# A change to a kernel

A Trainium2 kernel in Tile. Each change is traced through the code before it is run; then its result is given, and at the end why.

## The inputs

From the reference program:

~~~python
D_MODEL = 1024
BATCH = 1
SEQ = 512
DEPTH = 2
DEC_BATCH = 8
DEC_SEQ = 4
PAST_LEN = 2048
PAGE_SIZE = 128
HEAD_DIM = 64
SWA_Q_HEADS = 8
SWA_KV_HEADS = 2
SWA_GROUP = SWA_Q_HEADS // SWA_KV_HEADS
WINDOW = 128
ROPE_THETA = 10000.0
GLA_HEADS = 4
GLA_DK = 64
GLA_DV = 128
GLA_LOWRANK = 16
GLA_GATE_TEMP = 16.0
GLA_CHUNK = 64
MEM_LEN = 256
XA_HEADS = 4
XA_HEAD_DIM = 128
XA_W = XA_HEADS * XA_HEAD_DIM
D_FF = 2816
EPS = 1e-6
SWA_Q_W = SWA_Q_HEADS * HEAD_DIM
SWA_KV_W = SWA_KV_HEADS * HEAD_DIM
GLA_K_W = GLA_HEADS * GLA_DK
GLA_V_W = GLA_HEADS * GLA_DV
MIX_W = SWA_Q_W + GLA_V_W
_IN_WIDTHS = (SWA_Q_W, SWA_KV_W, SWA_KV_W, GLA_K_W, GLA_K_W, GLA_V_W, GLA_V_W, GLA_LOWRANK)
IN_W = sum(_IN_WIDTHS)
IN_SPLITS = tuple(int(s) for s in np.cumsum(_IN_WIDTHS)[:-1])
kernel_name = "hymba_swa_gla_macaron_memxattn_step"
~~~

The reference program's inputs, by name, type and shape:

~~~text
x_prompt: float32 [1, 512, 1024]
x_sample: float32 [8, 4, 1024]
cache_swa_k: float32 [2, 8, 128, 2, 64]
cache_swa_v: float32 [2, 8, 128, 2, 64]
state_gla: float32 [2, 8, 4, 64, 128]
cache_mem_k: float32 [2, 8, 256, 4, 128]
cache_mem_v: float32 [2, 8, 256, 4, 128]
mem_prompt: float32 [1, 256, 1024]
ffn1_norm: float32 [2, 1024]
ffn1_wg: float32 [2, 1024, 2816]
ffn1_wu: float32 [2, 1024, 2816]
ffn1_wd: float32 [2, 2816, 1024]
mix_norm: float32 [2, 1024]
w_in: float32 [2, 1024, 2320]
swa_q_norm: float32 [2, 64]
swa_k_norm: float32 [2, 64]
swa_sinks: float32 [2, 8]
gla_w_gate: float32 [2, 16, 256]
gla_b_gate: float32 [2, 256]
gla_out_norm: float32 [2, 128]
w_out: float32 [2, 1024, 1024]
xa_norm: float32 [2, 1024]
mem_norm: float32 [2, 1024]
xa_wq: float32 [2, 1024, 512]
xa_wk: float32 [2, 1024, 512]
xa_wv: float32 [2, 1024, 512]
xa_q_norm: float32 [2, 128]
xa_k_norm: float32 [2, 128]
xa_wo: float32 [2, 512, 1024]
ffn2_norm: float32 [2, 1024]
ffn2_wg: float32 [2, 1024, 2816]
ffn2_wu: float32 [2, 1024, 2816]
ffn2_wd: float32 [2, 2816, 1024]
~~~

## The kernel

This version passes the check below. Parts that the changes do not touch are left out, as marked.

~~~python
from contextlib import ExitStack
import concourse.bass as bass
import concourse.tile as tile
from concourse import mybir
from concourse._compat import with_exitstack
F32 = mybir.dt.float32
F32R = mybir.dt.float32r
U32 = mybir.dt.uint32
AF = mybir.ActivationFunctionType
ALU = mybir.AluOpType
AX = mybir.AxisListType
PSUM = bass.MemoryType.PSUM
L = 2
D = 1024
KB = 8
T = 512
NB = 8
NT = 4
S = NB * NT
N = T + S
HN = N // 2
FF = 22
CHUNKS = [2, 4, 4, 4, 4, 4]
MEM = 256
SL_GU1, SL_DN1, SL_IN, SL_OUT = 0, 44, 66, 84
SL_XK, SL_XV, SL_XQ, SL_XO = 92, 96, 100, 104
SL_GU2, SL_DN2, NSL = 108, 152, 174
C_G1, C_GM, C_GX, C_G2, C_GMEM = 0, 8, 16, 24, 32
C_QN, C_KN, C_ON, C_XQN, C_XKN, C_BG, C_SK, C_SKS, NC = 40, 41, 42, 43, 44, 45, 47, 55, 56
K_COS, K_SIN, K_RST, K_ID = 0, 544, 1088, 1632
K_MC, K_MP, K_NEG, K_SMP, K_BAT = 1760, 1888, 2016, 2144, 2464
K_SUM, K_ROW, K_HQ, K_HX, M_PRV, M_GLA, M_GLS, K_END = 2472, 2536, 2792, 2800, 2804, 2932, 3060, 3092
TOK = (0, 128, 256, 384, N - 128)
# ... lines 34 to 59 left out
):
    nc = tc.nc
    act, dve, pe, pool = nc.scalar, nc.vector, nc.tensor, nc.gpsimd
    cst = ctx.enter_context(tc.tile_pool(name="cst", bufs=1))
    bigp = ctx.enter_context(tc.tile_pool(name="big", bufs=9))
    wp = ctx.enter_context(tc.tile_pool(name="w", bufs=1))
    tp = ctx.enter_context(tc.tile_pool(name="tmp", bufs=1))
    chp = ctx.enter_context(tc.tile_pool(name="cache", bufs=3))
    lay = ctx.enter_context(tc.tile_pool(name="lay", bufs=1))
    smp = ctx.enter_context(tc.tile_pool(name="sm", bufs=4))
    pm = ctx.enter_context(tc.tile_pool(name="pm", bufs=2, space=PSUM))
    pa = ctx.enter_context(tc.tile_pool(name="pa", bufs=4, space=PSUM))
    def big(dt=F32):
        return bigp.tile([128, 4, N], dt, tag="big", name="big")
    BUFS = {"z": 3, "u": 6, "s": 4, "pt": 4, "r": 2}
    def tmp(tag, dt=F32):
        return tp.tile([128, N], dt, tag=tag, bufs=BUFS[tag], name=tag)
    def cache():
        return chp.tile([128, 1024], F32, tag="cache", name="cache")
    def psm():
        return pm.tile([128, 2, 512], F32, tag="pm", name="pm")
    def psa():
        return pa.tile([128, 512], F32, tag="pa", name="pa")
    def hv(t):
        return t.rearrange("p (a n) -> p a n", a=2)
    def load(l, i):
        raw = wp.tile([128, 1024], F32, tag="raw", bufs=3, name="raw")
        nc.sync.dma_start(out=raw, in_=wts[l, i])
        return raw
    xt = [cst.tile([128, N], F32, name=f"x{m}") for m in range(KB)]
    col = cst.tile([128, L, NC], F32, name="col")
    nc.sync.dma_start(out=col, in_=cols)
    for m in range(2):
        nc.sync.dma_start(out=xt[m], in_=x0[:, m, :])
    ready = load(0, SL_GU1)
    for m in range(2, KB):
        nc.sync.dma_start(out=xt[m], in_=x0[:, m, :])
    ready = [ready, load(0, SL_GU1 + 1)]
    kc = cst.tile([128, K_END], F32, name="kc")
    nc.sync.dma_start(out=kc, in_=consts)
    km = kc.bitcast(U32)
    eps = cst.tile([128, 1], F32, name="eps")
    dve.memset(eps, 1e-6)
    nsink = cst.tile([128, L, 9], F32, name="nsink")
    dve.tensor_scalar(out=nsink, in0=col[:, :, C_SK:C_SK + 9], scalar1=-1.0, scalar2=None, op0=ALU.mult)
    cos, sin, rst = kc[:, K_COS:K_COS + N], kc[:, K_SIN:K_SIN + N], kc[:, K_RST:K_RST + N]
    ident = kc[:, K_ID:K_ID + 128]
    ones = cst.tile([128, 128], F32, name="ones")
    pool.memset(ones, 1.0)
    sum_q, sum_x = (kc[:, K_SUM + 32 * i:K_SUM + 32 * i + 32] for i in range(2))
    sum_k, one = sum_q[:, 0:2], ones[:, 0:1]
    neg = kc[:, K_NEG:K_NEG + 128]
    qbd = cst.tile([128, NB, 32], F32, name="qbd")
    pool.memset(qbd, 0.0)
    gbd = cst.tile([128, 2, N], F32, name="gbd")
    pool.memset(gbd, 0.0)
    am = [cst.tile([128, 4, 128], F32, name=f"am{i}") for i in range(2)]
    for a in am:
        pool.memset(a, 0.0)
    ams = cst.tile([32, 4, 32], F32, name="ams")
    pool.memset(ams, 0.0)
    AHEAD = 1
    made, order = [], []
    for l in range(L):
        def ffn_order(gu, dn):
            f, d = 0, dn
            for c, n in enumerate(CHUNKS):
                order.extend((l, gu + 2 * f + i) for i in range(2 * n))
                f += n
                if c:
                    order.extend((l, d + i) for i in range(CHUNKS[c - 1]))
                    d += CHUNKS[c - 1]
            order.extend((l, d + i) for i in range(CHUNKS[-1]))
        ffn_order(SL_GU1, SL_DN1)
        order.extend((l, SL_IN + i) for i in (2, 3, 0, 1, *range(4, 18)))
        order.extend((l, SL_OUT + i) for i in (4, 5, 6, 7, 0, 1, 2, 3))
        for s in (SL_XK, SL_XQ, SL_XV, SL_XO):
            order.extend((l, s + i) for i in range(4))
        ffn_order(SL_GU2, SL_DN2)
    def weights(l, i):
        while order and len(made) <= AHEAD:
            made.append((order[0], *parts(*order.pop(0))))
        slab, hi, lo = made.pop(0)
        assert slab == (l, i)
        return hi, lo
    def parts(l, i):
        raw = ready.pop(0) if ready else load(l, i)
        hi = wp.tile([128, 1024], F32R, tag="hi", bufs=2, name="hi")
        lo = wp.tile([128, 1024], F32R, tag="lo", bufs=2, name="lo")
        act.copy(out=hi, in_=raw)
        dve.tensor_tensor(out=lo, in0=raw, in1=hi.bitcast(F32), op=ALU.subtract)
        return hi, lo
    def split(src, hi, lo):
        act.copy(out=hi, in_=src)
        dve.tensor_tensor(out=lo, in0=src, in1=hi.bitcast(F32), op=ALU.subtract)
    def product(ps, terms, first=False):
        if first:
            steps = [q for wh, wl, xh, xl in terms for q in ((wh, xh), (wh, xl), (wl, xh))]
        else:
            steps = [q for wh, _, xh, xl in terms for q in ((wh, xh), (wh, xl))]
            steps += [(wl, xh) for _, wl, xh, _ in terms]
        for i, (w, x) in enumerate(steps):
            for h in range(2):
                pe.matmul(
                    ps[:, h, :HN], w, x[:, h * HN:(h + 1) * HN], start=i == 0, stop=i == len(steps) - 1
                )
    def rows(n=5):
        return smp.tile([128, 2, n, 1], F32, tag="rows", bufs=3, name="rows")
    def by_token(ps, c, sq, cols):
        for b, t in enumerate(TOK):
            pe.matmul(ps[:, b, c:c + cols.shape[1]], sq[:, t:t + 128], cols, start=True, stop=True)
    def roots(rt, ps, inv):
        act.activation(out=rt[:, 0], in_=ps, func=AF.Sqrt, scale=inv, bias=eps)
        dve.reciprocal(out=rt[:, 0], in_=rt[:, 0])
        dve.tensor_tensor(out=rt[:, 1], in0=rt[:, 0], in1=rt[:, 0], op=ALU.mult)
    def inverse(parts, rt, inv, w, scale):
        n = rt.shape[2]
        v = smp.tile([128, 5, 8], F32, tag="inv", bufs=4, name="inv")[:, 0:n, 0:w]
        for b, ps in parts:
            e = b + ps.shape[1]
            vb = v[:, b:e]
            if len(ps.shape) == 4:
                vb = vb.rearrange("p b (j e) -> p b j e", e=ps.shape[3])
            r2 = rt[:, 1, b:e]
            if len(ps.shape) == 4:
                r2 = r2.unsqueeze(3)
            dve.tensor_tensor(out=vb, in0=ps, in1=r2.to_broadcast(list(ps.shape)), op=ALU.mult)
        act.activation(out=v, in_=v, func=AF.Sqrt, scale=inv, bias=eps)
        dve.reciprocal(out=v, in_=v)
        dve.scalar_tensor_tensor(
            out=v, in0=v, scalar=scale, in1=rt[:, 0].to_broadcast([128, n, w]), op0=ALU.mult, op1=ALU.mult
        )
        return v
    def row_sums(sqs, sel):
        comp = tmp("z")
        for s in halves():
            ps = psa()
            for j, sq in enumerate(sqs):
                pe.matmul(
                    ps[32 * j:32 * j + 32, :HN], sel, sq[:, s], start=True, stop=True, tile_position=(0, 32 * j)
                )
            act.copy(out=comp[:, s], in_=ps[:, :HN])
        out = [(0, psa().rearrange("p (b j c) -> p b j c", b=4, j=4)), (4, psa()[:, 0:128].rearrange("p (b j c) -> p b j c", b=1, j=4))]
        for b, t in enumerate(TOK):
            pe.transpose(out[b // 4][1][:, b % 4].rearrange("p j c -> p (j c)"), comp[:, t:t + 128], ident)
        return out
    def by_row(v, w, mask):
        ps = psa()[:, 0:2 * w].rearrange("p (g h) -> p g h", g=2)
        for g in range(2):
            pe.matmul(
                ps[:, g, :], kc[:, K_ROW + 128 * g:K_ROW + 128 * g + 128], v[:, 4, 0:w], start=True, stop=True
            )
        f = smp.tile([128, 2, 9], F32, tag="byrow", bufs=2, name="byrow")
        dve.tensor_tensor(
            out=f[:, :, 0:w], in0=ps, in1=kc[:, mask:mask + w].unsqueeze(1).to_broadcast([128, 2, w]), op=ALU.mult
        )
        dve.tensor_reduce(out=f[:, :, 8:9], in_=f[:, :, 0:w], axis=AX.X, op=ALU.add)
        return f[:, :, 8]
    def spread_tokens(ps, tail, v):
        for b in range(4):
            pe.transpose(ps[:, b * 128:b * 128 + 128], v[:, b].to_broadcast([128, 128]), ident)
        pe.matmul(tail, v[:, 4].to_broadcast([128, 128]), ident[:, 96:128], start=True, stop=True)
    class Normed:
        def __init__(self, g):
            self.g = g
            self.hi, self.lo = [big(F32R), big(F32R)], [big(F32R), big(F32R)]
            self.acc = tmp("u")
            self.r = tmp("r")
            self.rt = rows()
        def operands(self, m):
            g = self.g[:, m:m + 1]
            hi, lo = self.hi[m // 4][:, m % 4, :], self.lo[m // 4][:, m % 4, :]
            act.activation(out=hi, in_=xt[m], func=AF.Copy, scale=g)
            dve.scalar_tensor_tensor(
                out=lo, in0=xt[m], scalar=g, in1=hi.bitcast(F32), op0=ALU.mult, op1=ALU.subtract
            )
        def squares(self, m):
            if m == 0:
                act.activation(out=self.acc, in_=xt[m], func=AF.Square)
            else:
                sq = tmp("u")
                act.activation(out=sq, in_=xt[m], func=AF.Square)
                dve.tensor_tensor(out=self.acc, in0=self.acc, in1=sq, op=ALU.add)
            if m == KB - 1:
                ps = psa()[:, 0:5].rearrange("p (b h) -> p b h", b=5)
                by_token(ps, 0, self.acc, one)
                roots(self.rt, ps, 1.0 / D)
                r = self.rt[:, 0, :, 0:1]
                ps, tail = psa(), psa()
                spread_tokens(ps, tail[:, 0:S], r)
                act.copy(out=self.r[:, 0:T], in_=ps)
                act.copy(out=self.r[:, T:N], in_=tail[:, 0:S])
        def block(self, m):
            if m < KB - 2:
                self.operands(m)
                self.squares(m)
            else:
                self.squares(m)
                self.operands(m)
        def terms(self, hi, lo):
            out = []
            for k in range(KB):
                c = slice(k * 128, k * 128 + 128)
                out.append((hi[:, c], lo[:, c], self.hi[k // 4][:, k % 4, :], self.lo[k // 4][:, k % 4, :]))
            return out
        def scaled(self, ps, dst):
            dve.tensor_tensor(out=hv(dst), in0=ps[:, :, :HN], in1=hv(self.r), op=ALU.mult)
    def residual(ps, m, scale, nxt):
        x = xt[m]
        if scale == 1.0:
            dve.tensor_tensor(out=hv(x), in0=ps[:, :, :HN], in1=hv(x), op=ALU.add)
        else:
            dve.scalar_tensor_tensor(
                out=hv(x), in0=ps[:, :, :HN], scalar=scale, in1=hv(x), op0=ALU.mult, op1=ALU.add
            )
        if nxt is not None:
            nxt.block(m)
    def halves():
        return [slice(0, HN), slice(HN, N)]
    def taken(ps, g, dst):
        sq = tmp("u")
        act.activation(out=hv(dst), in_=ps[:, :, :HN], func=AF.Copy, scale=g)
        act.activation(out=hv(sq), in_=ps[:, :, :HN], func=AF.Square)
        return sq
    def ffn(l, nx, gu, dn, nxt, late=False, aside=None):
        def up(f, hh, hl):
            g, u = psm(), psm()
            hi, lo = weights(l, gu + 2 * f)
            if late and f == 0:
                for m in range(KB):
                    nx.squares(m)
            product(g, nx.terms(hi, lo))
            hi, lo = weights(l, gu + 2 * f + 1)
            product(u, nx.terms(hi, lo))
            t = tmp("z")
            nx.scaled(g, t)
            act.activation(out=t, in_=t, func=AF.Silu)
            v = tmp("u")
            dve.tensor_tensor(out=hv(v), in0=u[:, :, :HN], in1=hv(t), op=ALU.mult)
            dve.tensor_tensor(out=v, in0=v, in1=nx.r, op=ALU.mult)
            split(v, hh, hl)
        sl = [0]
        def down(n, hh, hl, last):
            per = 8 // n
            for q in range(KB // per):
                hi, lo = weights(l, dn + sl[0])
                sl[0] += 1
                for i in range(per):
                    ps = psm()
                    product(ps, [
                        (hi[:, (f * per + i) * 128:(f * per + i + 1) * 128],
                         lo[:, (f * per + i) * 128:(f * per + i + 1) * 128], hh[:, f, :], hl[:, f, :])
                        for f in range(n)
                    ])
                    residual(ps, q * per + i, 0.5, last)
        prev, f0 = None, 0
        for n in CHUNKS:
            hh, hl = big(F32R), big(F32R)
            for i in range(n):
                up(f0 + i, hh[:, i, :], hl[:, i, :])
            f0 += n
            if prev is not None:
                down(*prev, None)
            prev = (n, hh, hl)
            if aside is not None and f0 == 10:
                aside()
        down(*prev, nxt)
    def swa_scores(l, n, kv, qt, kt, fq):
        sink, ns = col[:, l, C_SK + 4 * kv:C_SK + 4 * kv + 4], nsink[:, l, 4 * kv:4 * kv + 4]
        q0 = n * 128
        rows = slice(64 * kv, 64 * kv + 64)
        s = tmp("s")[:, :512].rearrange("p (j k) -> p j k", j=4)
        prev = km[:, M_PRV:M_PRV + 128].unsqueeze(1).to_broadcast([128, 4, 128])
        if n == 0:
            ps = psm()[:, 0].rearrange("p (j k) -> p j k", j=4)
            for j in range(4):
                pe.matmul(ps[:, j, :], qt[rows, j, 0:128], kt[rows, 0:128], start=True, stop=True)
            act.copy(out=s, in_=ps)
            dve.copy_predicated(out=s, mask=prev, data=neg.unsqueeze(1).to_broadcast([128, 4, 128]))
        else:
            ps = psm().rearrange("p a (j k) -> p (a j) k", j=2)
            for j in range(4):
                pe.matmul(ps[:, j, :], qt[rows, j, q0:q0 + 128], kt[rows, q0 - 128:q0 + 128], start=True, stop=True)
            act.copy(out=s, in_=ps[:, :, 128:256])
            dve.copy_predicated(out=s, mask=prev, data=ps[:, :, 0:128])
        sm = smp.tile([128, 4, 4], F32, tag="sm", name="sm")
# ... lines 346 to 350 left out
        for j in range(4):
            act.activation(
                out=s[:, j, :], in_=s[:, j, :], func=AF.Exp, scale=f[:, j:j + 1], bias=nm[:, j:j + 1],
                accum_out=su[:, j:j + 1],
            )
        dve.tensor_tensor(out=es, in0=nm, in1=sink, op=ALU.add)
        act.activation(out=es, in_=es, func=AF.Exp)
        dve.tensor_tensor(out=su, in0=su, in1=es, op=ALU.add)
        dve.reciprocal(out=su, in_=su)
        dve.tensor_tensor(out=s, in0=s, in1=su.unsqueeze(2).to_broadcast([128, 4, 128]), op=ALU.mult)
# ... lines 361 to 363 left out
        out = []
        for m in (K_MC, K_MP)[:1 if n == 0 else 2]:
            out.append(tmp("pt")[:, :512])
            dve.tensor_tensor(
                out=out[-1].rearrange("p (j k) -> p j k", j=4), in0=pt,
# ... lines 369 to 371 left out
    def swa_values(n, pts, vtok, ah, al):
        o = psa()
        for kv in range(2):
            rows = slice(64 * kv, 64 * kv + 64)
            for i, p in enumerate(pts[kv]):
                pe.matmul(o[rows, :], vtok[:, n - i, rows], p, start=i == 0, stop=i == len(pts[kv]) - 1)
        q = slice(n * 128, n * 128 + 128)
        split(o.rearrange("p (j k) -> p j k", j=4), ah[:, :, q], al[:, :, q])
    def swa_sample(l, qt, kt, fq, vs, ah, al):
# ... lines 381 to 385 left out
        for kv in range(2):
            rows = slice(64 * kv, 64 * kv + 64)
            act.copy(
                out=qbd[rows, :, 16 * kv:16 * kv + 16].rearrange("p b (j t) -> p j b t", j=4),
                in_=qt[rows, :, T:N].rearrange("p j (b t) -> p j b t", t=NT),
            )
        ps = psa()[:, :320].rearrange("p (g k) -> p g k", g=2)
        for b in range(NB):
            r = slice(32 * (b % 4), 32 * (b % 4) + 32)
            pe.matmul(
                ps[r, b // 4, 0:128], qbd[:, b, :], kch[:, b * 128:b * 128 + 128], start=True, stop=True,
                tile_position=(0, 32 * (b % 4)),
            )
        for g in range(2):
# ... lines 400 to 402 left out
            )
        s = tmp("s")[:, :320].rearrange("p (g k) -> p g k", g=2)
        dve.tensor_tensor(
            out=s, in0=ps, in1=kc[:, K_SMP:K_SMP + 320].rearrange("p (g k) -> p g k", g=2), op=ALU.add
        )
        sm = smp.tile([128, 4, 4], F32, tag="sm", name="sm")
        nm, es, su = sm[:, 0, 0:2], sm[:, 1, 0:2], sm[:, 2, 0:2]
        dve.tensor_reduce(out=es, in_=s, axis=AX.X, op=ALU.max)
        dve.scalar_tensor_tensor(out=nm, in0=es, scalar=-1.0, in1=f, op0=ALU.mult, op1=ALU.mult)
        dve.tensor_scalar(out=nm, in0=nm, scalar1=nsink[:, l, 8:9], scalar2=None, op0=ALU.min)
        for g in range(2):
            act.activation(
                out=s[:, g, :], in_=s[:, g, :], func=AF.Exp, scale=f[:, g:g + 1], bias=nm[:, g:g + 1],
                accum_out=su[:, g:g + 1],
            )
        act.activation(out=es, in_=nm, func=AF.Exp, bias=col[:, l, C_SKS:C_SKS + 1])
        dve.tensor_tensor(out=su, in0=su, in1=es, op=ALU.add)
        dve.reciprocal(out=su, in_=su)
        dve.tensor_tensor(out=s, in0=s, in1=su.unsqueeze(2).to_broadcast([128, 2, 160]), op=ALU.mult)
        pt = psa()
        for g in range(2):
            pe.transpose(pt[:, g * 128:g * 128 + 128], s[:, g, 0:128], ident)
            pe.transpose(pt[0:32, 256 + g * 128:256 + g * 128 + 128], s[:, g, 128:160], ident)
        pts = tmp("pt")
        act.copy(out=pts[:, 0:256], in_=pt[:, 0:256])
        act.copy(out=pts[0:32, 256:512], in_=pt[0:32, 256:512])
        o = psa()
        pe.matmul(o[:, 0:256], vs, pts[0:32, 256:512], start=True, stop=False)
        for b in range(NB):
            pe.matmul(
                o[:, 32 * b:32 * b + 32], vch[:, b * 128:b * 128 + 128], pts[:, 32 * b:32 * b + 32],
                start=False, stop=b == NB - 1,
            )
        ov = o[:, 0:256].rearrange("p (b v j t) -> p v j b t", b=NB, v=2, j=4)
        for kv in range(2):
            rows = slice(64 * kv, 64 * kv + 64)
            split(
                ov[rows, kv],
# ... lines 441 to 443 left out
    def mixer(l, nx, nxt):
        nc.sync.dma_start(out=o_ks[l, :, 0:124, :], in_=ck[l, :, 4:128, :])
        nc.sync.dma_start(out=o_vs[l, :, 0:124, :], in_=cv[l, :, 4:128, :])
        wl = lay.tile([128, KB, 32], F32, tag="wlr", name="wlr")
        nc.sync.dma_start(out=wl, in_=wlr[l])
        wg = lay.tile([128, 256], F32, tag="w1", name="wgate")
# ... lines 450 to 453 left out
        def raw_block(i):
            hi, lo = weights(l, SL_IN + i)
            ps = psm()
            product(ps, nx.terms(hi, lo))
            return ps
        def block(i, dst):
            nx.scaled(raw_block(i), dst)
        qk = big()
        q_t, k_t = [qk[:, 0, :], qk[:, 1, :]], [qk[:, 2, :], qk[:, 3, :]]
        ktok = lay.tile([128, 4, 256], F32, tag="ktok", name="ktok")
        kst = lay.tile([32, 256], F32, tag="w1", name="kst")
        ends = lay.tile([128, 2, 16], F32, tag="ends", name="ends")
        for i in range(2):
            block(2 + i, k_t[i])
        zl = tmp("z")
        for h in range(2):
            ps = psa()
            for i in range(2):
                for g in range(4):
                    pe.matmul(
                        ps[32 * g:32 * g + 32, :HN], wl[:, 2 * g + i, :], xt[2 * g + i][:, h * HN:(h + 1) * HN],
                        start=(i == 0), stop=(i == 1), tile_position=(0, 32 * g),
                    )
            s = slice(h * HN, (h + 1) * HN)
            dve.tensor_tensor(out=zl[:, s], in0=ps[:, :HN], in1=nx.r[:, s], op=ALU.mult)
        cum = []
        for i in range(2):
            bg = col[:, l, C_BG + i:C_BG + i + 1]
            e, la = tmp("u"), tmp("z")
            for s in halves():
                ps = psa()[:, :HN]
                pe.matmul(ps, wg[:, i * 128:i * 128 + 128], zl[:, s], start=True, stop=True)
                act.activation(out=e[:, s], in_=ps, func=AF.Abs, bias=bg)
                dve.tensor_scalar(out=la[:, s], in0=ps, scalar1=bg, scalar2=0.0, op0=ALU.add, op1=ALU.min)
            act.activation(out=e, in_=e, func=AF.Exp, scale=-1.0)
            act.activation(out=e, in_=e, func=AF.Ln, bias=1.0)
            dve.tensor_tensor(out=la, in0=la, in1=e, op=ALU.subtract)
            c = lay.tile([128, N], F32, tag=f"cum{i}", name="cum")
            dve.tensor_tensor_scan(out=c, data0=rst, data1=la, initial=0.0, op0=ALU.mult, op1=ALU.add)
            cum.append(c)
        for i in range(2):
# ... lines 495 to 497 left out
        vgs = lay.tile([32, 4, 128], F32, tag="vgs", name="vgs")
        for h in range(4):
            z = tmp("z")
            block(4 + h, z)
            ps = psa()
# ... lines 503 to 508 left out
        for i in range(2):
            e = tmp("u")
            act.activation(out=e, in_=cum[i], func=AF.Exp, scale=1.0 / 16)
            dve.scalar_tensor_tensor(out=q_t[i], in0=q_t[i], scalar=0.125, in1=e, op0=ALU.mult, op1=ALU.mult)
        for i in range(2):
            e, d = tmp("u"), tmp("u")
            c = cum[i]
            cp, cs = c[:, 0:T].rearrange("p (c t) -> p c t", t=64), c[:, T:N].rearrange("p (c t) -> p c t", t=NT)
# ... lines 517 to 523 left out
            )
            act.activation(out=d, in_=d, func=AF.Exp, scale=-1.0 / 16)
            act.activation(out=ends[:, i, 0:8].unsqueeze(2), in_=cp[:, :, 63:64], func=AF.Exp, scale=1.0 / 16)
            act.activation(out=ends[:, i, 8:16].unsqueeze(2), in_=cs[:, :, NT - 1:NT], func=AF.Exp, scale=1.0 / 16)
            dve.tensor_tensor(out=d, in0=d, in1=k_t[i], op=ALU.mult)
# ... lines 529 to 539 left out
        def normed(os, c0):
            sm = smp.tile([128, 4, 4], F32, tag="sm", name="sm")
# ... lines 542 to 560 left out
        def gla_prompt(n, st):
# ... lines 562 to 573 left out
            for c in range(2):
# ... lines 575 to 583 left out
                new = smp.tile([128, 2, 128], F32, tag="state", bufs=3, name="state")
# ... lines 585 to 614 left out
        def gla_sample():
# ... lines 616 to 651 left out
            sm = smp.tile([128, 4, 4], F32, tag="sm", name="sm")
# ... lines 653 to 664 left out
        def gla_states(st0):
            osv = o_ss[l].rearrange("b (i h) d v -> (h d) b i v", i=2)
            for b in range(0, NB, 2):
                up = psa().rearrange("p (b i v) -> p b i v", b=2, i=2)
                for e in range(2):
                    kdm = smp.tile([32, 256], F32, tag="kdm", bufs=1, name="kdm")
# ... lines 671 to 688 left out
        kt = lay.tile([128, N], F32, tag="kt", name="kt")
        qt = big()
        sqs = []
        def rotated(i):
# ... lines 693 to 695 left out
            if i == 0:
# ... lines 697 to 705 left out
                pe.matmul(tail, kb[:, 4, :], ident[:, 96:128], start=True, stop=True)
            else:
                sqs.append(sq)
            t = tmp("z")
            for p in range(4):
                nc.sync.dma_start(out=t[32 * p:32 * p + 32, :], in_=dst[32 * (p ^ 1):32 * (p ^ 1) + 32, :])
            dve.tensor_tensor(out=t, in0=t, in1=sin, op=ALU.mult)
            dve.tensor_tensor(out=dst, in0=dst, in1=cos, op=ALU.mult)
            dve.tensor_tensor(out=dst, in0=dst, in1=t, op=ALU.add)
            if i == 0:
                dve.tensor_tensor(out=kt[:, 0:T], in0=kt[:, 0:T], in1=ks, op=ALU.mult)
                dve.tensor_tensor(out=kt[:, T:N], in0=kt[:, T:N], in1=tail, op=ALU.mult)
        st = None
        for i in range(5):
            rotated(i)
# ... lines 721 to 726 left out
        def gated(h):
            z = tmp("z")
            block(14 + h, z)
            act.activation(out=z, in_=z, func=AF.Silu)
            dve.tensor_tensor(out=bt[:, h, :], in0=z, in1=bt[:, h, :], op=ALU.mult)
        vt = tmp("z")
        block(13, vt)
        gated(0)
        vtok = lay.tile([128, 4, 128], F32, tag="vtok", name="vtok")
        ps = psa()
# ... lines 737 to 739 left out
        ps = psa()
        pe.transpose(ps[0:32, 0:128], vt[:, T:N], ident)
        pe.transpose(ps[0:32, 128:256], kt[:, T:N], ident)
        vks = lay.tile([32, 256], F32, tag="vks", name="vks")
# ... lines 744 to 759 left out
        def output(half, q, hh, hl, last):
            hi, lo = weights(l, SL_OUT + 4 * half + q)
            for i in range(2):
                ps = psm()
                product(ps, [
                    (hi[:, (2 * k + i) * 128:(2 * k + i + 1) * 128],
                     lo[:, (2 * k + i) * 128:(2 * k + i + 1) * 128], hh[:, k, :], hl[:, k, :])
                    for k in range(4)
                ])
                residual(ps, 2 * q + i, 1.0, last)
        def output_b(q):
            output(1, q, bh, bl, None)
        output_b(0)
        swa_sample(l, qt, kt, fq, vks[:, 0:128], ah, al)
        for q in range(1, 4):
            output_b(q)
        for q in range(4):
            output(0, q, ah, al, nxt)
    mrt = cst.tile([128, 2, 2, 1], F32, name="mrt")
    def memory_rows():
        acc = tmp("z")[:, 0:MEM]
        for q in range(2):
            mt = cache().rearrange("p (k s) -> p k s", k=4)
            nc.sync.dma_start(out=mt, in_=mem[:, 4 * q:4 * q + 4, :])
            act.activation(out=mt, in_=mt, func=AF.Square)
            a2 = acc if q == 0 else tmp("u")[:, 0:MEM]
            dve.tensor_reduce(out=a2, in_=mt.rearrange("p k s -> p s k"), axis=AX.X, op=ALU.add)
            if q:
                dve.tensor_tensor(out=acc, in0=acc, in1=a2, op=ALU.add)
        ps = psa()[:, 0:2].rearrange("p (c h) -> p c h", c=2)
        for c in range(2):
            pe.matmul(ps[:, c, :], acc[:, c * 128:c * 128 + 128], one, start=True, stop=True)
        roots(mrt, ps, 1.0 / D)
    def memory_keys(l):
# ... lines 794 to 796 left out
        mh, ml = mhl
        ps = psm()
        pk = ps.rearrange("p a (b s) -> p (a b) s", b=2)
        for q in range(2):
            mt = cache().rearrange("p (k s) -> p k s", k=4)
            nc.sync.dma_start(out=mt, in_=mem[:, 4 * q:4 * q + 4, :])
            for i in range(4):
                k = 4 * q + i
                g = col[:, l, C_GMEM + k:C_GMEM + k + 1]
                act.activation(out=mh[:, k, :], in_=mt[:, i, :], func=AF.Copy, scale=g)
                dve.scalar_tensor_tensor(
                    out=ml[:, k, :], in0=mt[:, i, :], scalar=g, in1=mh[:, k, :].bitcast(F32),
                    op0=ALU.mult, op1=ALU.subtract,
                )
                if k % 2 == 0:
                    hi, lo = weights(l, SL_XK + k // 2)
                for a in range(3):
                    st, sp = k == 0 and a == 0, k == KB - 1 and a == 2
                    w, x = (hi, hi, lo)[a], (mh, ml, mh)[a]
                    for h in range(4):
                        o = 512 * (k % 2) + 128 * h
                        pe.matmul(
                            pk[:, h, :], w[:, o:o + 128], x[:, k, :], start=st and h % 2 == 0, stop=sp and h % 2 == 1
                        )
        act.activation(out=mk, in_=pk, func=AF.Copy, scale=col[:, l, C_XKN:C_XKN + 1])
        sqs = psa()[:, 0:8].rearrange("p (c h) -> p c h", c=2)
        for h in range(4):
            sq = tmp("u")[:, 0:MEM]
            act.activation(out=sq, in_=pk[:, h, :], func=AF.Square)
            for c in range(2):
# ... lines 827 to 838 left out
    def memory_values(l, kv, mhl):
        mh, ml = mhl
        mv = kv[:, 1024:2048].rearrange("p (c w) -> p c w", c=2)
        pv = psm()
        for k in range(KB):
            if k % 2 == 0:
                hi, lo = weights(l, SL_XV + k // 2)
            o = slice(512 * (k % 2), 512 * (k % 2) + 512)
            for a in range(3):
                st, sp = k == 0 and a == 0, k == KB - 1 and a == 2
                w, x = (hi, lo, hi)[a], (mh, mh, ml)[a]
                for c in range(2):
                    pe.matmul(pv[:, c, :], x[:, k, c * 128:c * 128 + 128], w[:, o], start=st, stop=sp)
        for c in range(2):
            act.activation(out=mv[:, c, :], in_=pv[:, c, :], func=AF.Copy, scale=mrt[:, 0, c])
        nc.sync.dma_start(out=o_mv[l].rearrange("(c s) w -> s c w", c=2), in_=mv)
    XS = 128 ** -0.5
    def softmax(ps, n, dst, f):
        sm = smp.tile([128, 4, 4], F32, tag="sm", name="sm")
# ... lines 858 to 860 left out
        for e in range(n):
            act.activation(
                out=dst[e // 2][:, e % 2, :], in_=ps[:, e, :], func=AF.Exp, scale=f[:, e:e + 1], bias=nm[:, e:e + 1],
                accum_out=su[:, e:e + 1],
            )
        dve.reciprocal(out=su, in_=su)
        for i, d in enumerate(dst):
            dve.tensor_tensor(
                out=d, in0=d, in1=su[:, 2 * i:2 * i + 2].unsqueeze(2).to_broadcast([128, 2, MEM]), op=ALU.mult
            )
    def turned(s):
        pt = psa()
        for e in range(2):
            for c in range(2):
                pe.transpose(pt[:, (2 * e + c) * 128:(2 * e + c + 1) * 128], s[:, e, c * 128:c * 128 + 128], ident)
        pts = tmp("pt")[:, 0:512]
        act.copy(out=pts, in_=pt)
        return pts
    def pair():
        return tmp("s")[:, 0:512].rearrange("p (e s) -> p e s", e=2)
    def cross(l, nx, nxt):
        kv, mhl = memory_keys(l)
# ... lines 883 to 886 left out
        for h in range(4):
            hi, lo = weights(l, SL_XQ + h)
            ps = psm()
            product(ps, nx.terms(hi, lo))
            sqs.append(taken(ps, col[:, l, C_XQN:C_XQN + 1], qn[:, h, :]))
        fq = inverse([(b, t[:, :, :, 0]) for b, t in row_sums(sqs, sum_x)], nx.rt, 1.0 / 128, 4, XS)
# ... lines 893 to 897 left out
        def streamed(src, **how):
            t = big().rearrange("p a b -> p (a b)")[:, 0:2048]
            t = t.rearrange("p (b u v) -> p b u v", b=2, **how)
            nc.sync.dma_start(out=t, in_=src)
            return t
        def scores(n):
            ps = psm().rearrange("p a (e s) -> p (a e) s", e=2)
            for h in range(4):
                pe.matmul(ps[:, h, :], qn[:, h, 128 * n:128 * n + 128], mk[:, h, :], start=True, stop=True)
            dst = [pair(), pair()]
            softmax(ps, 4, dst, fq[:, n, :])
            return dst
        def values(n, dst):
            o = psa()
            for hp in range(2):
                pts = turned(dst[hp])
                for e in range(2):
                    h = 2 * hp + e
                    for c in range(2):
                        pe.matmul(
                            o[:, h * 128:h * 128 + 128], mv[:, c, h * 128:h * 128 + 128],
                            pts[:, (2 * e + c) * 128:(2 * e + c + 1) * 128], start=c == 0, stop=c == 1,
                        )
            q = slice(128 * n, 128 * n + 128)
            split(o.rearrange("p (h t) -> p h t", h=4), oh[:, :, q], ol[:, :, q])
        def sample_scores():
            ps = psa().rearrange("p (g s) -> p g s", g=2)
            for b in range(NB):
                if b % 2 == 0:
                    kt = streamed(cmk_t[l, b // 2], u=4)
                r = slice(32 * (b % 4), 32 * (b % 4) + 32)
                for h in range(4):
                    pe.matmul(
                        ps[r, b // 4, :], xbd[:, h, b, :], kt[:, b % 2, h, :], start=h == 0, stop=h == 3,
                        tile_position=(0, 32 * (b % 4)),
                    )
            ss = tmp("z")[:, 0:512].rearrange("p (e s) -> p e s", e=2)
            softmax(ps, 2, [ss], by_row(fq, 4, K_HX))
            return ss
        def sample_values(g, pts):
            o = psa()
            for e in range(4):
                b = 4 * g + e
                if b % 2 == 0:
                    vt = streamed(cmv[l, b:b + 2].rearrange("b (c s) w -> s b c w", c=2), u=2)
                r = slice(32 * e, 32 * e + 32)
                for c in range(2):
                    pe.matmul(
                        o[r, :], pts[:, (2 * g + c) * 128 + 32 * e:(2 * g + c) * 128 + 32 * e + 32],
                        vt[:, b % 2, c, :], start=c == 0, stop=c == 1, tile_position=(0, 32 * e),
                    )
            ob = tmp("s")[:, 0:512]
            act.copy(out=ob, in_=o)
            ot = psa().rearrange("p (h b c) -> p h b c", h=4, b=4)
            for h in range(4):
                pe.transpose(ot[:, h].rearrange("p b c -> p (b c)"), ob[:, h * 128:h * 128 + 128], ident)
            for h in range(4):
                d = slice(T + 16 * g, T + 16 * g + 16)
                split(
                    ot[:, h, :, 4 * h:4 * h + 4],
                    oh[:, h, d].rearrange("p (b t) -> p b t", t=NT),
                    ol[:, h, d].rearrange("p (b t) -> p b t", t=NT),
                )
        ps0 = scores(0)
        ss = sample_scores()
        oh, ol = big(F32R), big(F32R)
        ps1 = scores(1)
        values(0, ps0)
        ps2 = scores(2)
        values(1, ps1)
        pts = turned(ss)
        sample_values(0, pts)
        ps3 = scores(3)
        values(2, ps2)
        sample_values(1, pts)
        values(3, ps3)
        for q in range(4):
            hi, lo = weights(l, SL_XO + q)
            for i in range(2):
                ps = psm()
                product(ps, [
                    (hi[:, (2 * k + i) * 128:(2 * k + i + 1) * 128],
                     lo[:, (2 * k + i) * 128:(2 * k + i + 1) * 128], oh[:, k, :], ol[:, k, :])
                    for k in range(4)
                ])
                residual(ps, 2 * q + i, 1.0, nxt)
    nx = Normed(col[:, 0, C_G1:C_G1 + KB])
    for m in range(KB):
        nx.operands(m)
    for l in range(L):
        nm = Normed(col[:, l, C_GM:C_GM + KB])
        ffn(l, nx, SL_GU1, SL_DN1, nm, late=l == 0, aside=memory_rows if l == 0 else None)
        nq = Normed(col[:, l, C_GX:C_GX + KB])
        mixer(l, nm, nq)
        n2 = Normed(col[:, l, C_G2:C_G2 + KB])
        cross(l, nq, n2)
        nx = Normed(col[:, l + 1, C_G1:C_G1 + KB]) if l + 1 < L else None
        ffn(l, n2, SL_GU2, SL_DN2, nx)
    for m in range(KB):
        nc.sync.dma_start(out=o_x[:, m, :], in_=xt[m])
_OUTS = [
    (128, KB, N), (L, 128, 128), (L, 128, 128), (L, 4, 64, 128), (L, 128, 4, MEM), (L, MEM, 512),
    (L, NB, 128, 128), (L, NB, 128, 128), (L, NB, 4, 64, 128),
]
def _constants(np):
    half = 32
    inv = (10000.0 ** (-np.arange(half) / half)).astype(np.float32)
    pos = np.concatenate([np.arange(T), np.tile(2048 + np.arange(NT), NB)]).astype(np.float32)
    ang = (inv[:, None] * pos[None, :]).astype(np.float64)
    c, s = np.cos(ang), np.sin(ang)
    k = np.zeros((128, K_END), np.float32)
    k[:, K_COS:K_COS + N] = np.concatenate([c, c, c, c])
    k[:, K_SIN:K_SIN + N] = np.concatenate([-s, s, -s, s])
    tok = np.arange(N)
    k[:, K_RST:K_RST + N] = np.where(tok < T, tok % 64 != 0, (tok - T) % NT != 0)
    k[:, K_ID:K_ID + 128] = np.eye(128)
    p = np.arange(128)
    for e in range(2):
        k[64 * e:64 * e + 64, K_SUM + e] = 1.0
    k[:, K_SUM + 32] = 1.0
    r = p % 32
    for h in range(8):
        k[:, K_HQ + h] = (r // 16 == h % 2) & (r % 16 // 4 == h // 2)
    for h in range(4):
        k[:, K_HX + h] = r // 4 == h
    for b in range(NB):
        for t in range(NT):
            k[96 + NT * b + t, K_ROW + 128 * (b // 4):K_ROW + 128 * (b // 4) + 128] = (p // 32 == b % 4) & (p % NT == t)
    k[:, K_MC:K_MC + 128] = p[:, None] <= p[None, :]
    k[:, K_MP:K_MP + 128] = p[:, None] > p[None, :]
    k[:, K_NEG:K_NEG + 128] = -1e30
    r, b4 = p % 32 % NT, p // 32
    for g in range(2):
        o = K_SMP + 160 * g
        k[:, o:o + 128] = np.where(p[None, :] > r[:, None], 0.0, -1e30)
        n = np.arange(S)
        ok = (n[None, :] // NT == 4 * g + b4[:, None]) & (n[None, :] % NT <= r[:, None])
        k[:, o + 128:o + 160] = np.where(ok, 0.0, -1e30)
    k[:S, K_BAT:K_BAT + NB] = np.arange(S)[:, None] // NT == np.arange(NB)[None, :]
    k[:, M_PRV:M_PRV + 128] = p[None, :] > p[:, None]
    k[:, M_GLA:M_GLA + 128] = (p[:, None] // 64 == p[None, :] // 64) & (p[:, None] <= p[None, :])
    n = np.arange(S)
    k[:S, M_GLS:M_GLS + S] = (n[:, None] // NT == n[None, :] // NT) & (n[:, None] <= n[None, :])
    return k
def _arrays(np, x):
# ... lines 1043 to 1051 left out
    def by_rows(w):
        return w.reshape(w.shape[0] // 128, 128, w.shape[1])
    def wide(w):
        return by_rows(w).reshape(KB, 128, -1, 128).transpose(2, 1, 0, 3).reshape(-1, 128, 1024)
    def deep(w):
        n = w.shape[0] // 128
        return by_rows(w).reshape(n, 128, n, -1).transpose(2, 1, 0, 3).reshape(n, 128, 1024)
    slabs = np.empty((L, NSL, 128, 1024), f)
    for l in range(L):
# ... lines 1061 to 1071 left out
        for o, name in ((SL_XK, "xa_wk"), (SL_XV, "xa_wv")):
            slabs[l, o:o + 4] = x[name][l].reshape(4, 2, 128, 512).transpose(0, 2, 1, 3).reshape(4, 128, 1024)
        slabs[l, SL_XQ:SL_XO] = wide(x["xa_wq"][l])
        slabs[l, SL_XO:SL_GU2] = deep(x["xa_wo"][l])
    out["wts"] = slabs
    wlr = np.zeros((L, 128, KB, 32), f)
    wlr[:, :, :, 0:16] = x["w_in"][:, :, 2304:2320].reshape(L, KB, 128, 16).transpose(0, 2, 1, 3)
    out["wlr"] = wlr
    wgate = np.zeros((L, 4, 32, 256), f)
    wgate[:, :, 0:16, :] = x["gla_w_gate"][:, None]
    out["wgate"] = wgate.reshape(L, 128, 256)
    cols = np.empty((128, L, NC), f)
# ... lines 1084 to 1090 left out
    cols[:, :, C_BG:C_BG + 2] = x["gla_b_gate"].reshape(L, 2, 128).transpose(2, 0, 1)
    cols[:, :, C_SK:C_SK + 8] = x["swa_sinks"][None]
    cols[:, :, C_SKS] = np.tile(np.repeat(x["swa_sinks"], NT, axis=1), (1, 4)).T
    out["cols"] = cols
# ... lines 1095 to 1103 left out
def kernel(**inputs):
# ... lines 1105 to 1108 left out
    from concourse.bass_utils import run_bass_kernel_spmd as _run
    nc = _bacc.Bacc("TRN2", target_bir_lowering=False, num_devices=1, dynamic_dma_scratch_size=1024)
    arrays, args = {}, []
    for name, a in _arrays(_np, {k: _np.asarray(v) for k, v in inputs.items()}).items():
        a = _np.ascontiguousarray(a)
        arrays[f"in_{name}_dram"] = a
        args.append(nc.dram_tensor(f"in_{name}_dram", a.shape, _mybir.dt.from_np(a.dtype), kind="ExternalInput").ap())
    for i, shape in enumerate(_OUTS):
        args.append(nc.dram_tensor(f"out_{i}_dram", shape, _mybir.dt.float32, kind="ExternalOutput").ap())
    with _tile.TileContext(nc, schedule_with_timeline_sim=True) as tc:
        decoder_kernel(tc, *args)
    r = _run(nc, [arrays], core_ids=[0])
    y, kp, vp, sp, mk, mv, ks, vs, ss = (r.results[0][f"out_{i}_dram"] for i in range(len(_OUTS)))
    y = y.transpose(2, 1, 0).reshape(N, D)
    return (
# ... lines 1124 to 1135 left out
~~~

## The check

Each version is built for the chip and then run in the instruction-level simulator with its race detector on. The run must end, and the outputs must be finite and agree with the reference within bounds. A version can fail by a data race, a semaphore race, a deadlock, NaN or inf, wrong values, a read of memory that it has not written, or a refusal by the build. The simulator fills memory that was never written with NaN and refuses most reads of bytes that still belong to an earlier tile. Tile gives a tile its slot at its first write; tiles of one tag take their slots in the order in which the code first writes them, while other ready work may be reordered; a deadlock over slots is found when the kernel is built.

## Change 1, to the kernel above

~~~diff
--- before.py
+++ after.py
@@ -152,17 +152,16 @@
     def split(src, hi, lo):
         act.copy(out=hi, in_=src)
         dve.tensor_tensor(out=lo, in0=src, in1=hi.bitcast(F32), op=ALU.subtract)
-    def product(ps, terms, first=False):
+    def product(ps, terms, first=False, cuts=None):
         if first:
             steps = [q for wh, wl, xh, xl in terms for q in ((wh, xh), (wh, xl), (wl, xh))]
         else:
             steps = [q for wh, _, xh, xl in terms for q in ((wh, xh), (wh, xl))]
             steps += [(wl, xh) for _, wl, xh, _ in terms]
         for i, (w, x) in enumerate(steps):
-            for h in range(2):
-                pe.matmul(
-                    ps[:, h, :HN], w, x[:, h * HN:(h + 1) * HN], start=i == 0, stop=i == len(steps) - 1
-                )
+            for h, s in enumerate(cuts or halves()):
+                if s is not None:
+                    pe.matmul(ps[:, h, :s.stop - s.start], w, x[:, s], start=i == 0, stop=i == len(steps) - 1)
     def rows(n=5):
         return smp.tile([128, 2, n, 1], F32, tag="rows", bufs=3, name="rows")
     def by_token(ps, c, sq, cols):
@@ -264,14 +263,16 @@
             return out
         def scaled(self, ps, dst):
             dve.tensor_tensor(out=hv(dst), in0=ps[:, :, :HN], in1=hv(self.r), op=ALU.mult)
-    def residual(ps, m, scale, nxt):
-        x = xt[m]
-        if scale == 1.0:
-            dve.tensor_tensor(out=hv(x), in0=ps[:, :, :HN], in1=hv(x), op=ALU.add)
+    def residual(ps, m, scale, nxt, cuts=None):
+        if cuts is None:
+            parts = [(hv(xt[m]), ps[:, :, :HN])]
         else:
-            dve.scalar_tensor_tensor(
-                out=hv(x), in0=ps[:, :, :HN], scalar=scale, in1=hv(x), op0=ALU.mult, op1=ALU.add
-            )
+            parts = [(xt[m][:, s], ps[:, h, :s.stop - s.start]) for h, s in enumerate(cuts)]
+        for x, p in parts:
+            if scale == 1.0:
+                dve.tensor_tensor(out=x, in0=p, in1=x, op=ALU.add)
+            else:
+                dve.scalar_tensor_tensor(out=x, in0=p, scalar=scale, in1=x, op0=ALU.mult, op1=ALU.add)
         if nxt is not None:
             nxt.block(m)
     def halves():
@@ -958,6 +959,13 @@
                     oh[:, h, d].rearrange("p (b t) -> p b t", t=NT),
                     ol[:, h, d].rearrange("p (b t) -> p b t", t=NT),
                 )
+        def terms(w, i):
+            hi, lo = w
+            return [
+                (hi[:, (2 * k + i) * 128:(2 * k + i + 1) * 128],
+                 lo[:, (2 * k + i) * 128:(2 * k + i + 1) * 128], oh[:, k, :], ol[:, k, :])
+                for k in range(4)
+            ]
         ps0 = scores(0)
         ss = sample_scores()
         oh, ol = big(F32R), big(F32R)
@@ -965,21 +973,25 @@
         values(0, ps0)
         ps2 = scores(2)
         values(1, ps1)
+        ps3 = scores(3)
         pts = turned(ss)
         sample_values(0, pts)
-        ps3 = scores(3)
         values(2, ps2)
         sample_values(1, pts)
+        w = weights(l, SL_XO)
+        early = [psm(), psm()]
+        a, b = slice(0, 256), slice(256, N)
+        for i in range(2):
+            product(early[i], terms(w, i), cuts=(a, None))
         values(3, ps3)
-        for q in range(4):
-            hi, lo = weights(l, SL_XO + q)
+        for i in range(2):
+            product(early[i], terms(w, i), cuts=(None, b))
+            residual(early[i], i, 1.0, nxt, cuts=(a, b))
+        for q in range(1, 4):
+            w = weights(l, SL_XO + q)
             for i in range(2):
                 ps = psm()
-                product(ps, [
-                    (hi[:, (2 * k + i) * 128:(2 * k + i + 1) * 128],
-                     lo[:, (2 * k + i) * 128:(2 * k + i + 1) * 128], oh[:, k, :], ol[:, k, :])
-                    for k in range(4)
-                ])
+                product(ps, terms(w, i))
                 residual(ps, 2 * q + i, 1.0, nxt)
     nx = Normed(col[:, 0, C_G1:C_G1 + KB])
     for m in range(KB):
~~~

### Trace

1. Inventory of the diff.
   - `product` gains `cuts`. It writes `ps[:, h, :s.stop - s.start]` (tag `pm`, two banks per tile) and skips a half that is `None`.
   - `residual` gains `cuts`. It writes `xt[m]` in one or two pieces from `ps`.
   - `terms(w, i)` in `cross` builds operands from `hi`, `lo`, `oh`, `ol`.
   - `ps3 = scores(3)` moves above `turned(ss)` and `sample_values(0, pts)`. Tags: `pm`, `sm`, `s`, and indirectly `pa`.
   - `w = weights(l, SL_XO)`, two `psm()` tiles in `early`, and products over columns 0:256 come before `values(3, ps3)`.
   - After `values(3, ps3)` come products over 256:544 and residuals for m = 0, 1, then q = 1..3 as full products.

2. `product` with default cuts. `halves()` gives 0:272 and 272:544, so each width is 272 = HN, and the start and stop conditions are unchanged. `halves` is defined later in the enclosing function, but it is looked up only when `product` is called, after all definitions. The old callers emit the same matmuls.

3. `product` with `cuts=(a, None)`, then `(None, b)`. a = 0:256 writes bank 0 of the tile, 256 columns. b = 256:544 writes bank 1, 288 columns. Does the second call's `start` clear the bits of the first group? The Trainium skill's PSUM page puts the zero region at one 2 KiB bank. h = 0 and h = 1 are 512 fp32 apart, which is exactly one bank. Both widths are below 512. Each bank has its own complete group of 12 matmuls, so nothing is cleared across groups.

4. `residual` with cuts. m = 0 and 1: `xt[m][:, 0:256]` reads `ps[:, 0, :256]`, and `xt[m][:, 256:544]` reads `ps[:, 1, :288]`. The pieces cover 544 columns once. One input is PSUM, one SBUF, which is legal for the Vector engine. The local name `parts` hides the outer function only inside `residual`, which never calls it.

5. Early operands. The columns 0:256 of `oh` and `ol` are written by `values(0)` (0:128) and `values(1)` (128:256), both earlier in the code. Columns 256:384 come from `values(2)`, 384:512 from `values(3)`, and 512:544 from the two `sample_values` calls. All of those precede the b products. No unwritten column is read.

6. Weights. `weights(l, SL_XO)` makes XO+0 and XO+1 and pops XO+0, filling two `hi` and two `lo` slots. No other `weights` call stands before the last use of `w`, and then XO+1 is requested. The order list matches 0, 1, 2, 3.

7. `pm` slots, two of them. The scores tiles are p0, p1, p2, p3, and then e0, e1. e0 needs p2 released, by the exps of `softmax`; e1 needs p3 released likewise. Between e0 and its residual no other `psm()` is called: `values(3)` uses only `psa()`. The pair is consumed before q = 1 asks for another. This tag does not block by itself.

8. Tag `s`, with `BUFS["s"]` = 4. Users in this section are `pair()` twice per `scores`, and `ob = tmp("s")` in `sample_values`. `ss` is tag `z`. In the old order:
   - scores(0): s1, s2. scores(1): s3, s4. values(0) frees s1, s2.
   - scores(2): s5, s6. values(1) frees s3, s4.
   - sample_values(0): `ob` = s7, with s5, s6, s7 live, so one slot is spare.
   - scores(3): s8 takes the spare slot, s9 takes the slot of s7 after its four transposes. values(2) then frees s5, s6 before the second `ob`.

   That order never needs a slot whose release comes later.

9. The same tag in the new order.
   - After values(1), s5 and s6 (held in `ps2`) are live.
   - scores(3) is written next: s7, s8, first written by `out=dst[e // 2][:, e % 2, :]` of the exps. Four of four slots are live.
   - sample_values(0) then does `ob = tmp("s")[:, 0:512]` and `act.copy(out=ob, in_=o)`. This is s9, a fifth tile.

   Which release can serve s9? s5 and s6 are last read by `turned(dst[hp])` in `values(2, ps2)`, and s7, s8 by `values(3, ps3)`. Both calls stand after sample_values(0).

10. Can reordering rescue it, by running the transposes of values(2) before the copy into `ob`? Those transposes write `pt = psa()`, tag `pa`. Tiles of one tag are first written in code order. In sample_values(0) the `pa` tiles are `o`, then `ot`, and `ot` is first written by `pe.transpose(ot[:, h]..., ob[:, ...], ident)`, which reads `ob`. The `pt` of values(2) is a later `pa` tile, so its first write must follow that of `ot`. The cycle is:
    - the copy into `ob` needs the slot of s5;
    - the slot of s5 needs the transposes from s5 into `pt`;
    - `pt` needs `ot` to be first written;
    - `ot` needs `ob`.

    Free `pa` slots do not matter, because the edge is one of order. The left-out lines 858 to 860 of `softmax` cannot drop the later reads of s5 by `turned`, which are printed. The cycle stands.

11. Could a slot of `s` be free for another reason? Tiles of this tag from `swa_scores` and `swa_sample` are older and only compete for slots; they add none. Tag `pt` has four slots: `pts` of `ss` plus two in flight for values, which fits. The left-out parts of `cross` (883 to 886, 893 to 897) cannot raise the buffer count set by `BUFS`.

12. Weighing. The cuts, banks, columns and weight order are sound. The moved `scores(3)` makes five `s` tiles needed at once with four slots, and the tag order of `pa` bars the only reordering that would free one. It is met on every schedule, in layer 0 already, while the kernel is being built. The forecast is a deadlock over slots.

Verdict before the run: it deadlocks (chance of passing: 4 in 100).

### Result

The version deadlocked.

~~~text
DeadlockException: Deadlock detected!
Tile hi_7540 (needed by I-7542, InstTensorCopy from kernel.py::149) is waiting for a slot of tag 'hi' (without tag= or offset=, a tile's tag is its name) of pool 'w' (bufs=2); all of that tag's slots are held by hi_7157, hi_7447.
Tile raw_7771 (needed by I-7772, InstDMACopy from kernel.py::87) is waiting for a slot of tag 'raw' (without tag= or offset=, a tile's tag is its name) of pool 'w' (bufs=3); all of that tag's slots are held by raw_7538, raw_7606, raw_7674.
Tile s_7377 (needed by I-7378, InstTensorCopy from kernel.py::951) is waiting for a slot of tag 's' (without tag= or offset=, a tile's tag is its name) of pool 'tmp' (bufs=4); all of that tag's slots are held by s_7303, s_7304, s_7345, s_7346.
If the tiles on a line above must be live at the same time, raise bufs= for their tag or give some of them another tag.
  line 1130, in kernel: with _tile.TileContext(nc, schedule_with_timeline_sim=True) as tc:
~~~

## Trying a fix

Steps 9 and 10 found this: s_7377 is `ob`, written at kernel.py::951, and s_7303, s_7304, s_7345, s_7346 are the tiles of `ps2` and `ps3`. A repair must give `ob` a slot outside tag `s`; `z` keeps the hoisted `scores(3)`.

~~~diff
--- before.py
+++ after.py
@@ -948,5 +948,5 @@
                         vt[:, b % 2, c, :], start=c == 0, stop=c == 1, tile_position=(0, 32 * e),
                     )
-            ob = tmp("s")[:, 0:512]
+            ob = tmp("z")[:, 0:512]
             act.copy(out=ob, in_=o)
             ot = psa().rearrange("p (h b c) -> p h b c", h=4, b=4)
~~~

Tag `s` now peaks at four tiles, the pairs of `ps2` and `ps3`. Tag `z` has three slots; `ss` and both `ob` tiles fit even if live together, and `turned(ss)` precedes the first `ob`. No space total grows. A left-out line of `cross` could hold a `z` tile, but the release of `ss` would still serve the second `ob`. The early products may hide a further fault, though their banks, columns and weight slots count out soundly. Chance of passing: 90 in 100.

The patched version passed the check.

The run confirms that `ob` in tag `z` ends the deadlock and that the early products, cuts and hoisted `scores(3)` pass together; no run tested them singly, and the patched version was not run on a chip. The patch cures the fault and gives up no part of the change. "A repair must give `ob` a slot outside tag `s`" is too strong: `ps3 = scores(3)` put back after `sample_values(0, pts)` would also end this deadlock by the count of step 8, though it gives up the hoist and no run tried it.

## Why change 1 failed

The deciding rule, from the check's description, is that tiles of one tag are first written in code order, so the `pt` of `values(2, ps2)` waits its turn behind `ot`. Before the change `scores(3)` stood after `sample_values(0, pts)`: `ob` was the third live tile of four, and its own release served the second pair of `scores(3)`.

On a chip. The build stops while the instructions are being ordered, so no program exists and nothing reaches a chip.

The trace in hindsight. The verdict was right. Steps 8 to 10 decided it.

Step 6 is false where it says "`weights(l, SL_XO)` makes XO+0 and XO+1". With `AHEAD = 1` and XV before XO in `order`, the call for XV+3 already made XO+0, so this call makes only XO+1. Two `hi` slots are full either way.

The deadlock settles the doubt of step 10, whether reordering could rescue the version. The patched version confirms that steps 2 to 5 hid no second fault the check could see. Step 7 rests on printed code: the exps of `softmax` are the last reads of the scores tiles, and the left-out lines 858 to 860 stand before them.

To carry over. When a block that allocates tiles moves above another user of the same tag, count the tiles live at each first write against `bufs`. Where they exceed it, check whether the reads that would free a slot must themselves wait for the blocked write, for instance through a tile of another tag whose turn comes after one that needs the blocked tile.
